# A change to a kernel

A Trainium2 kernel in raw Bass. Each change is traced through the code before it is run; then its result is given, and at the end why.

## The inputs

From the reference program:

~~~python
D_MODEL = 1024
BATCH = 1
SEQ = 1024
DEPTH = 2
N_MIXERS = 2
N_ATTN_LAYERS = (DEPTH + 1) // 2
N_POOL_LAYERS = DEPTH // 2
N_HEADS = 8
HEAD_DIM = D_MODEL // (2 * N_HEADS)
V_DIM = 2 * HEAD_DIM
QK_WIDTH = 2 * N_HEADS * HEAD_DIM
ROT_DIM = HEAD_DIM // 4
ROPE_THETA = 500000.0
Q_BLOCK = 128
SUBLN_EPS = 1e-5
POOL_WINDOWS = (2, 4, 8, 16)
N_POOL_GROUPS = len(POOL_WINDOWS)
POOL_GROUP_DIM = D_MODEL // N_POOL_GROUPS
N_GROUPS = 4
EXPERTS_PER_GROUP = 8
N_EXPERTS = N_GROUPS * EXPERTS_PER_GROUP
TOP_K = 2
D_EXPERT = D_MODEL // 2
MOE_BLOCK = 128
ROUTER_BIAS_SCALE = 0.01
DEEPNORM_ALPHA = (2 * DEPTH) ** 0.25
DEEPNORM_BETA = (8 * DEPTH) ** -0.25
LN_EPS = 1e-5
CHUNK = 64
EPS = 1e-6
ROPE_THETA_2 = 10000.0
RET_HEADS = 4
RET_HEAD_DIM = 64
RET_WIDTH = RET_HEADS * RET_HEAD_DIM
MLA_HEADS = 8
MLA_NOPE = 64
MLA_ROPE = 32
MLA_V = 64
MLA_WIDTH = MLA_HEADS * MLA_V
MLA_Q_RANK = 256
MLA_KV_RANK = 128
GLA_HEADS = 4
GLA_DK = 32
GLA_DV = 64
GLA_KWIDTH = GLA_HEADS * GLA_DK
def setup_inputs(seed=0):
    out = dict(first_inputs(seed))
    for name, value in second_inputs(seed + 1).items():
        if name != "x":
            out[name + "_2"] = value
    return out
def setup_inputs(seed=0):
    import zlib
    import numpy as np
    out = dict(_drawn_inputs(seed))
    spreads = {}
    factors = {'attn_lk1': 3.566,
     'attn_lq2': 4.2,
     'attn_sub_g': 4.379,
     'pool_scale': 6.112,
     'moe_b_grp_router': 6.973,
     'moe_b_exp_router': 5.045,
     'norm_w_2': 6.9,
     'ada_b_2': 2.87,
     'mla_q_norm_2': 8.0,
     'w_uq_2': 2.723,
     'mla_kv_norm_2': 8.0,
     'gla_b_g2_2': 8.0,
     'gla_norm_2': 8.0,
     'final_norm_2': 2.874}
    for name, (base, spread) in spreads.items():
        noise = np.random.default_rng([zlib.crc32(name.encode()), seed]).standard_normal(out[name].shape)
        drawn = base * np.exp(spread * noise) if base else spread * noise
        out[name] = jnp.asarray(drawn.astype(out[name].dtype))
    for name, factor in factors.items():
        out[name] = (out[name] * factor).astype(out[name].dtype)
    return out
~~~

## The kernel

This version passes the check below. Parts that the changes do not touch are left out, as marked.

~~~python
import math
from contextlib import ExitStack
import numpy as np
import concourse.bass as bass
from concourse import mybir
F32 = mybir.dt.float32
I32 = mybir.dt.int32
ALU = mybir.AluOpType
ACT = mybir.ActivationFunctionType
AX = mybir.AxisListType
P = 128
SEQ = 1024
D = 1024
TILES = SEQ // P
KC = D // P
# ... lines 16 to 19 left out
QKV = 3 * D
# ... lines 21 to 26 left out
GROUPS, PER_GROUP = 4, 8
EXPERTS = GROUPS * PER_GROUP
DE = D // 2
OVER = 2 * SEQ // P
BLOCKS = EXPERTS + OVER
BCOLS = BLOCKS + 2
POOL_WINDOWS = (2, 4, 8, 16)
PG = D // len(POOL_WINDOWS)
# ... lines 35 to 47 left out
NCHUNK = 6
CW = IN_COLS // NCHUNK
def constant_parts():
    p = np.arange(P)[:, None]
    c = np.arange(P)[None, :]
    f = np.float32
    parts = {
        "ident": (p == c).astype(f),
        "causal": np.where(c > p, f(NEG), f(0)),
        "chunked": np.where((c >= CH) & (p < CH), f(NEG), f(0)),
        "before": (p < c).astype(f),
        "iota": np.broadcast_to(np.arange(P, dtype=f), (P, P)),
        "token": (p + P * np.arange(TILES)[None, :]).astype(f),
    }
    inv = f(500000.0) ** (-np.arange(0, ROT, 2, dtype=f) / f(ROT))
    ang = np.arange(SEQ, dtype=f)[:, None] * inv[None, :].astype(f)
# ... lines 64 to 72 stand in the diff
    parts["decay"] = (np.exp(lg[None, :, None] * np.abs(i - j)) * scale).reshape(P, -1)
    head = 2 * np.arange(2)[None, :, None] + (np.arange(P) // RD)[:, None, None]
    parts["rqw"] = np.exp(lg[head] * (np.arange(P)[None, None, :] % CH + 1.0)).reshape(P, -1)
    parts["rkw"] = np.exp(lg[None, :] * (CH - 1.0 - np.arange(P)[:, None] % CH)) * scale
    parts["ra"] = np.exp(CH * lg[head[:, :, 0]])
    parts["rbd"] = (p // RD == c // RD).astype(f)
    parts["gbd"] = (p // GDK == np.arange(GH * GDV)[None, :] // GDV).astype(f)
    parts["ghead"] = (p // GDK == np.arange(GH)[None, :]).astype(f)
# ... lines 81 to 86 stand in the diff
    def __enter__(self):
        self.stack = ExitStack()
        self.sems = []
        return self
    def sb(self, name, shape, dt=F32):
        return self.stack.enter_context(self.nc.sbuf_tensor(f"{self.name}_{name}", shape, dt))
    def ps(self, name, shape):
        return self.stack.enter_context(self.nc.psum_tensor(f"{self.name}_{name}", shape, F32))
    def sem(self, name):
        s = self.nc.alloc_semaphore(f"{self.name}_{name}")
        self.sems.append(s)
        return s
    def __exit__(self, *exc):
        self.stack.close()
        if exc[0] is None:
            self.nc.clear_and_free_semaphores(self.sems)
            self.nc.all_engine_barrier()
class Chain:
    def __init__(self, eng, sem, base=0):
        self.eng, self.sem, self.base, self.n = eng, sem, base, 0
    def __call__(self, ins):
        self.n += 1
        ins.then_inc(self.sem, 1)
        return ins
    def wait(self):
        self.eng.wait_ge(self.sem, self.base + self.n)
def rows(ap, i):
    return ap[i * P:(i + 1) * P, :] if isinstance(i, int) else ap[bass.ds(i * P, P), :]
def load_columns(eng, w, src, c, width, ready):
    s = slice(c * width, (c + 1) * width)
    eng.dma_start(w[:, :, s], src[:, s].rearrange("(k p) n -> p k n", p=P)).then_inc(ready, 16)
# ... lines 118 to 120 left out
def phase_qkv(nc, K, x, w_qkv, qkv, y=None):
    with Phase(nc, "qkv") as ph:
# ... lines 123 to 129 left out
        w_in = [ph.sem(f"w_in{c}") for c in range(NCHUNK)]
        x_in, tp_ready, xT_ready = (ph.sem(n) for n in ("x_in", "tp_ready", "xT_ready"))
        acc_ready, row_ready, stored, rope = (ph.sem(n) for n in ("acc_ready", "row_ready", "stored", "rope"))
        rot_done, zero_set, zeroed = ph.sem("rot_done"), ph.sem("zero_set"), ph.sem("zeroed")
        zero = ph.sb("zero", [P, D])
        with nc.Block() as block:
# ... lines 136 to 159 left out
            def _(pe):
                with pe.Fori(0, TILES) as i:
# ... lines 162 to 168 left out
                    for c in range(NCHUNK):
                        pe.wait_ge(w_in[c], 16)
# ... lines 171 to 208 left out
def phase_attention(nc, K, name, q, k, v, out, maps, dk, dv, mask, scale, lam_parts=None, sub_g=None):
# ... lines 210 to 214 left out
    with Phase(nc, name) as ph:
# ... lines 216 to 224 left out
        qk_in, v_in, tp_ready, tp_copied, s_ready, exp_done, bias_ready, a_ready, o_ready, o_done, stored, own = (
            ph.sem(n) for n in ("qk_in", "v_in", "tp_ready", "tp_copied", "s_ready", "exp_done", "bias_ready",
                                "a_ready", "o_ready", "o_done", "stored", "own"))
        out_ready = o_done
        if diff:
            lq = ph.sb("lq", [P, 4, HD])
            lt = ph.sb("lt", [P, 2, HD])
            ls = ph.sb("ls", [P, 4])
# ... lines 233 to 236 left out
            l_in, l_sum, l_exp, ms_ready, rstd_ready, normed = (
                ph.sem(n) for n in ("l_in", "l_sum", "l_exp", "ms_ready", "rstd_ready", "normed"))
            out_ready = normed
        with nc.Block() as block:
            @block.sync
            def _(sp):
# ... lines 243 to 251 left out
                if diff:
                    for n, part in enumerate(lam_parts):
                        sp.dma_start(lq[:, n, :], part.partition_broadcast(P)).then_inc(l_in, 16)
                    sp.dma_start(gsub[:, :], sub_g.partition_broadcast(P)).then_inc(l_in, 16)
# ... lines 256 to 311 left out
            def _(act):
# ... lines 313 to 315 left out
                if diff:
                    act.wait_ge(l_sum, 1)
                    act.activation(ls[:, 2:4], ls[:, 0:2], ACT.Exp).then_inc(l_exp, 1)
                with act.Fori(0, HEADS) as h:
                    g = 0
                    def copy_group(dst, n, rows_):
                        nonlocal g
                        act.wait_ge(tp_ready, G * h + g + 1)
                        act.copy(dst, tp[0:rows_, g % 2, 0:n, :]).then_inc(tp_copied, 1)
# ... lines 325 to 343 left out
            def _(dve):
# ... lines 345 to 347 left out
                if diff:
# ... lines 349 to 354 left out
                    dve.reduce_sum(ls[:, 0:2], lt[:, :, :], axis=AX.X).then_inc(l_sum, 1)
# ... lines 356 to 427 left out
def with_constants(nc, stack, consts, body):
    parts = constant_parts()
    width = sum(a.shape[1] for a in parts.values())
    held = stack.enter_context(nc.sbuf_tensor("constants", [P, width], F32))
    K, at = {}, 0
    for name, a in parts.items():
        K[name] = held[:, at:at + a.shape[1]]
        at += a.shape[1]
    SETTLED.append(nc.alloc_semaphore("settled"))
    with Phase(nc, "load") as ph:
        loaded = ph.sem("loaded")
# ... lines 439 to 444 left out
def diff_attention(nc, K, qkv, lam_parts, sub_g, mix):
    def heads(base, width, ap=None):
        return lambda h: (ap if ap is not None else qkv)[:, bass.ds(h * width + base, width)].rearrange("(t p) c -> p t c", p=P)
    phase_attention(nc, K, "diff", heads(0, VD), heads(D, VD), heads(2 * D, VD), heads(0, VD, mix), 2, HD, VD,
# ... lines 449 to 453 left out
    dve.scalar_tensor_tensor(out[:, :], out[:, :], rstd[:, 0:1], gb[:, 1, :], ALU.mult, ALU.add).then_inc(h_ready, 1)
def layer_norm_steps(dve, ch, r, stats, mv, ms_ready):
    for c in range(2):
        ch(dve.bn_stats(stats[:, c, :], r[:, c * HALF:(c + 1) * HALF]))
    ch.wait()
    settle(dve)
# ... lines 460 to 466 stand in the diff
        wr = ph.sb("wr", [P, KC, NL])
        br = ph.sb("br", [P, NL])
        gb = ph.sb("gb", [P, 2, D])
        xin, res, r, hn = (ph.sb(n, [P, D]) for n in ("x", "res", "r", "hn"))
        xT, hT = ph.sb("xT", [P, KC, P]), ph.sb("hT", [P, KC, P])
# ... lines 472 to 476 left out
        w_in = [ph.sem(f"w_in{c}") for c in range(2)]
        small_in, x_in, res_in, tp_ready, tp_copied, acc_ready, r_ready = (ph.sem(n) for n in (
            "small_in", "x_in", "res_in", "tp_ready", "tp_copied", "acc_ready", "r_ready"))
        ms_ready, rstd_ready, h_ready, lg_ready, lg_done, stored, own = (ph.sem(n) for n in (
            "ms_ready", "rstd_ready", "h_ready", "lg_ready", "lg_done", "stored", "own"))
        with nc.Block() as block:
            @block.sync
            def _(sp):
                sp.dma_start(xin[:, :], mix[0:P, :]).then_inc(x_in, 16)
                for c in range(2):
                    load_columns(sp, w, w_out, c, HALF, w_in[c])
                sp.dma_start(res[:, :], h_in[0:P, :]).then_inc(res_in, 16)
                for n, row in enumerate((g, b)):
                    sp.dma_start(gb[:, n, :], row.partition_broadcast(P)).then_inc(small_in, 16)
                sp.dma_start(wr[:, :, 0:GROUPS], w_gr.rearrange("(k p) n -> p k n", p=P)).then_inc(small_in, 16)
# ... lines 492 to 497 stand in the diff
                    sp.wait_ge(r_ready, 2 * i + 4)
                    sp.dma_start(res[:, :], rows(h_in, i + 1)).then_inc(res_in, 16)
                    sp.wait_ge(h_ready, i + 1)
                    sp.dma_start(rows(h_out, i), hn[:, :]).then_inc(stored, 16)
                turn(0, 2)
                with sp.Fori(1, TILES - 1) as i:
                    turn(i, 4 * i)
                sp.wait_ge(h_ready, TILES)
                sp.dma_start(rows(h_out, TILES - 1), hn[:, :]).then_inc(stored, 16)
                sp.wait_ge(stored, 16 * (TILES + 1))
            @block.tensor
            def _(pe):
                def transposes(src, n):
                    for bnk in range(2):
                        pe.wait_ge(tp_copied, 2 * n + bnk + 1)
                        for k in range(4):
                            last = nc.tensor.transpose(tp[:, bnk, k, :], src[:, (4 * bnk + k) * P:(4 * bnk + k + 1) * P], K["ident"])
                        last.then_inc(tp_ready, 1)
                def product(i, c):
                    pe.wait_ge(w_in[c], 16)
# ... lines 518 to 522 left out
                def route(i, copied):
# ... lines 524 to 545 left out
                pe.wait_ge(small_in, 16 * 6)
# ... lines 547 to 553 left out
            def _(act):
                act.sem_inc(tp_copied, 1)
                act.sem_inc(tp_copied, 1)
                def copies(dst, n):
                    for bnk in range(2):
                        act.wait_ge(tp_ready, 2 * n + bnk + 1)
                        act.copy(dst[:, 4 * bnk:4 * bnk + 4, :], tp[:, bnk, :, :]).then_inc(tp_copied, 1)
# ... lines 561 to 568 left out
            def _(dve):
# ... lines 570 to 585 left out
                def put_logits(i):
                    dve.wait_ge(lg_ready, i + 1)
                    dve.tensor_tensor(logits[:, bass.ds(i, 1), :], lg[:, 0:1, 0:NL], br[:, :].unsqueeze(1), ALU.add).then_inc(lg_done, 1)
                dve.wait_ge(small_in, 16 * 6)
# ... lines 590 to 601 left out
def phase_route(nc, K, name, logits, gates, dest_i, tok_i, blk_i, pairs_i):
    T = TILES
    NL = GROUPS + EXPERTS
    with Phase(nc, name) as ph:
# ... lines 606 to 617 left out
        A = ph.sb("A", [P, T, 2, P])
# ... lines 619 to 627 left out
        own, m_ready, ranked, exp_in, exp_out, ab_ready, tok_ready = (ph.sem(n) for n in (
            "own", "m_ready", "ranked", "exp_in", "exp_out", "ab_ready", "tok_ready"))
        with nc.Block() as block:
# ... lines 631 to 639 left out
                nc.tensor.matmul(pr[:, :, :], K["before"], M[:, :, :], start=True, stop=False)
# ... lines 641 to 649 left out
            def _(dve):
# ... lines 651 to 727 left out
                for t in range(T):
                    for c, (s, b) in enumerate(((s1, b1), (s2, b2))):
                        ch(dve.tensor_scalar(A[:, t, c, :], K["iota"], s[:, t:t + 1], None, ALU.is_equal))
# ... lines 731 to 742 left out
                step(dve.reduce_sum(bexp[:, EXPERTS:BCOLS], over[:, :, :], axis=AX.X))
                step(dve.tensor_copy(bexp[:, 0:EXPERTS], K["iota"][:, 0:EXPERTS]))
                step(dve.tensor_copy(blk_i[:, :], bexp[:, :]))
                ts(sevens[:, :], sevens[:, :], 2.0, ALU.mult)
                ts(sevens[:, :], sevens[:, :], tot[:, 0:1], ALU.is_lt)
                step(dve.reduce_sum(tot[:, 1:2], sevens[:, :], axis=AX.X))
                ts(tot[:, 1:2], tot[:, 1:2], float(EXPERTS // 2), ALU.add)
# ... lines 750 to 760 stand in the diff
        sg, hh = ph.sb("sg", [P, DE]), ph.sb("hh", [P, DE])
        hT = ph.sb("hT", [P, FC, P])
        ysb = ph.sb("y", [P, 2, D])
        tp = ph.ps("tp", [P, 2, 4, P])
# ... lines 765 to 772 stand in the diff
        y_ready, y_done = ph.sem("y_ready"), ph.sem("y_done")
        stored = [ph.sem(f"stored{u}") for u in range(2)]
        def pairs(eng):
            return eng.value_load(pairs_i[0:1, 0:1], min_val=EXPERTS // 2, max_val=BLOCKS // 2)
        with nc.Block() as block:
# ... lines 778 to 792 stand in the diff
                def gather(b, u):
                    pool.tensor_copy(idx[:, u, :], tok_i[:, bass.ds(b, 1)] if not isinstance(b, int) else tok_i[:, b:b + 1]).then_inc(idx_ready, 1)
                    pool.wait_ge(idx_ready, b + 1)
                    settle(pool)
                    pool.indirect_dma_start(out=xg[:, u, :], out_offset=None, in_=h,
                                            in_offset=bass.IndirectOffsetOnAxis(ap=idx[:, u, :], axis=0)).then_inc(x_in, 16)
                gather(0, 0)
                with pool.Fori(0, n) as p:
# ... lines 801 to 807 left out
            def _(pe):
# ... lines 809 to 819 left out
                with pe.Fori(0, n) as p:
                    for u in range(2):
                        b = 2 * p + u
                        pe.wait_ge(gu_in[u], 32 * p + 32)
# ... lines 824 to 836 left out
                        pe.wait_ge(d_in[u], 16 * p + 16)
# ... lines 838 to 845 left out
            def _(act):
# ... lines 847 to 854 left out
                with act.Fori(0, n) as p:
                    for u in range(2):
# ... lines 857 to 862 left out
                        act.dma_start(y[bass.ds(b * P, P), :], ysb[:, u, :]).then_inc(stored[u], 16)
# ... lines 864 to 883 left out
def phase_combine(nc, K, name, h, y, gates, dest_i, g, b, out):
    with Phase(nc, name) as ph:
# ... lines 886 to 891 left out
        small_in, idx_ready, scaled, used, ms_ready, rstd_ready, h_ready, own = (
            ph.sem(n) for n in ("small_in", "idx_ready", "scaled", "used", "ms_ready", "rstd_ready", "h_ready", "own"))
        h_in, y_in, stored = ([ph.sem(f"{n}{u}") for u in range(2)] for n in ("h_in", "y_in", "stored"))
        PAIRS = TILES // 2
        with nc.Block() as block:
            @block.sync
            def _(sp):
                def load(i, u):
                    sp.dma_start(hin[:, u, :], rows(h, i)).then_inc(h_in[u], 16)
# ... lines 901 to 905 left out
                for n, row in enumerate((g, b)):
                    sp.dma_start(gb[:, n, :], row.partition_broadcast(P)).then_inc(small_in, 16)
# ... lines 908 to 918 left out
            def _(pool):
                pool.memset(half[:, :], -0.5).then_inc(rstd_ready, 1)
                pool.wait_ge(rstd_ready, 1)
                def gather(i, u):
                    col = slice(i, i + 1) if isinstance(i, int) else bass.ds(i, 1)
                    pool.tensor_copy(idx[:, u, :, :], dest_i[:, :, col]).then_inc(idx_ready, 1)
                    pool.wait_ge(idx_ready, i + 1)
                    settle(pool)
                    for c in range(2):
                        pool.indirect_dma_start(out=yin[:, u, c, :], out_offset=None, in_=y,
                                                in_offset=bass.IndirectOffsetOnAxis(ap=idx[:, u, c, :], axis=0)).then_inc(y_in[u], 16)
# ... lines 930 to 943 left out
            def _(act):
                with act.Fori(0, PAIRS) as p:
                    for u in range(2):
                        i = 2 * p + u
                        act.wait_ge(h_in[u], 16 * p + 16)
# ... lines 949 to 951 left out
            def _(dve):
                dve.wait_ge(small_in, 32)
# ... lines 954 to 956 left out
                with dve.Fori(0, PAIRS) as p:
                    for u in range(2):
# ... lines 959 to 961 left out
                        dve.wait_ge(y_in[u], 32 * p + 32)
                        ch(dve.scalar_tensor_tensor(r[:, u, :], yin[:, u, 0, :], gates[:, 0, bass.ds(i, 1)], r[:, u, :], ALU.mult, ALU.add))
                        ch.wait()
                        dve.scalar_tensor_tensor(r[:, u, :], yin[:, u, 1, :], gates[:, 1, bass.ds(i, 1)], r[:, u, :],
                                                 ALU.mult, ALU.add).then_inc(used, 1)
                        dve.wait_ge(used, i + 1)
# ... lines 968 to 974 stand in the diff
    with Phase(nc, "pool") as ph:
        w = ph.sb("w", [P, KC, D])
        wg = ph.sb("wg", [P, NG, CG, PG])
        lsb = ph.sb("ls", [P, D])
        xin = ph.sb("x", [P, D])
# ... lines 980 to 985 stand in the diff
        up = ph.ps("up", [P, 2, HALF])
        yp = ph.ps("yp", [P, 2, HALF])
        w_in_s, small_in, x_in, tp_ready, tp_copied, u_ready, u_copied, p_ready, y_ready, y_done, stored, own, padded = (
            ph.sem(n) for n in ("w_in", "small_in", "x_in", "tp_ready", "tp_copied", "u_ready", "u_copied", "p_ready",
                                "y_ready", "y_done", "stored", "own", "padded"))
        with nc.Block() as block:
            @block.sync
            def _(sp):
                sp.dma_start(xin[:, :], h[0:P, :]).then_inc(x_in, 16)
                for k in range(KC):
                    sp.dma_start(w[:, k, :], w_in[k * P:(k + 1) * P, :]).then_inc(w_in_s, 16)
# ... lines 997 to 1002 stand in the diff
                for g in range(NG):
                    sp.wait_ge(y_done, 2 + TILES // 2 * (g + 1))
                    sp.dma_start(mix[:, g * PG:(g + 1) * PG].rearrange("(t p) c -> p t c", p=P), ysb[:, :, :]).then_inc(stored, 16)
                sp.wait_ge(stored, 16 * NG)
            @block.tensor
            def _(pe):
                with pe.Fori(0, TILES) as i:
                    pe.wait_ge(x_in, 16 * i + 16)
                    for b in range(2):
                        pe.wait_ge(tp_copied, 2 * i + b + 1)
                        for k in range(4):
# ... lines 1014 to 1020 stand in the diff
                        pe.wait_ge(u_copied, 2 * ct + c + 1)
                        for k in range(KC):
                            last = nc.tensor.matmul(up[:, c, :], w[:, k, ct * P:(ct + 1) * P], hT[:, k, c * HALF:(c + 1) * HALF],
                                                    start=(k == 0), stop=(k == KC - 1))
                        last.then_inc(u_ready, 1)
                def outputs(g):
                    pe.wait_ge(p_ready, CG * (g + 1))
                    for t in range(TILES):
                        if t % 2 == 0:
                            pe.wait_ge(y_done, TILES // 2 * g + t // 2 + 1)
                        for k in range(CG):
                            last = nc.tensor.matmul(yp[:, t // 2 % 2, t % 2 * PG:(t % 2 + 1) * PG], pT[:, k, t * P:(t + 1) * P],
                                                    wg[:, g, k, :], start=(k == 0), stop=(k == CG - 1))
# ... lines 1034 to 1037 left out
                for g in range(NG):
                    if g + 1 < NG:
# ... lines 1040 to 1044 left out
            def _(act):
                act.sem_inc(tp_copied, 2)
                act.sem_inc(u_copied, 2)
                with act.Fori(0, TILES) as i:
                    for b in range(2):
                        act.wait_ge(tp_ready, 2 * i + b + 1)
                        act.activation(hT[:, 4 * b:4 * b + 4, bass.ds(i * P, P)], tp[:, b, :, :], ACT.Copy).then_inc(tp_copied, 1)
                act.wait_ge(padded, 1)
                for ct in range(KC):
                    if ct > 0:
                        act.wait_ge(p_ready, ct)
                    for c in range(2):
                        act.wait_ge(u_ready, 2 * ct + c + 1)
                        act.copy(u[:, PADW + c * HALF:PADW + (c + 1) * HALF], up[:, c, :]).then_inc(u_copied, 1)
            @block.vector
            def _(dve):
                ch = Chain(dve, own)
                ch(dve.memset(s[:, :, 0:PADW], 0.0))
                dve.memset(u[:, 0:PADW], 0.0).then_inc(padded, 1)
                ch.wait()
                dve.wait_ge(padded, 1)
                dve.sem_inc(y_done, 2)
                def window(ct):
                    g = ct // CG
                    dve.wait_ge(u_copied, 2 * ct + 4)
                    src, step, n = u[:, :], 1, 0
                    while step < POOL_WINDOWS[g]:
# ... lines 1072 to 1078 stand in the diff
                    dve.tensor_tensor(pT[:, ct % CG, :], s[:, n % 2, PADW:], u[:, PADW:], ALU.subtract).then_inc(p_ready, 1)
                    dve.wait_ge(p_ready, ct + 1)
                def outputs(g):
                    if g > 0:
                        dve.wait_ge(stored, 16 * g)
                    for t in range(0, TILES, 2):
# ... lines 1085 to 1091 stand in the diff
                    outputs(g)
                    if g + 1 < NG:
                        window(CG * (g + 1))
                        window(CG * (g + 1) + 1)
def phase_modulation(nc, K, name, c, ada_w, ada_b, norm_w, mod):
    with Phase(nc, name) as ph:
        w = ph.sb("w", [P, KC, 3 * D])
        cs = ph.sb("c", [P, KC])
        cb = ph.sb("cb", [P, KC, P])
        bb = ph.sb("bb", [P, 3 * D])
        nw = ph.sb("nw", [P, D])
        acc = ph.ps("acc", [P, NCHUNK, HALF])
        w_in, c_in, b_in, c_ready, c_act, acc_ready, own = (ph.sem(n) for n in (
            "w_in", "c_in", "b_in", "c_ready", "c_act", "acc_ready", "own"))
        with nc.Block() as block:
            @block.sync
            def _(sp):
                with nc.allow_non_contiguous_dma(reason="one column of c"):
                    sp.dma_start(cs[:, :], c.rearrange("o (k p) -> p (o k)", p=P)).then_inc(c_in, 16)
                for k in range(KC):
                    sp.dma_start(w[:, k, :], ada_w[k * P:(k + 1) * P, :]).then_inc(w_in, 16)
                sp.dma_start(bb[:, :], ada_b.partition_broadcast(P)).then_inc(b_in, 16)
                sp.dma_start(nw[:, :], norm_w.partition_broadcast(P)).then_inc(b_in, 16)
                sp.wait_ge(w_in, 16 * KC)
# ... lines 1116 to 1122 left out
            def _(pe):
                pe.wait_ge(c_ready, 1)
                for k in range(KC):
                    pe.wait_ge(w_in, 16 * KC)
# ... lines 1127 to 1145 left out
def phase_angles(nc, K, positions, tabs):
# ... lines 1147 to 1151 left out
    with Phase(nc, "angles") as ph:
# ... lines 1153 to 1156 left out
        p_in, own, r_ready, t_ready = (ph.sem(n) for n in ("p_in", "own", "r_ready", "t_ready"))
# ... lines 1158 to 1191 left out
def phase_project(nc, K, name, x, w_in, q_norm, w_uq, kv_norm, w_ukv, mod, tabs, proj, mq, mk, mkv):
    AB = 3
    with Phase(nc, name) as ph:
# ... lines 1195 to 1211 left out
        w_ready = [ph.sem(f"w_in{c}") for c in range(NCHUNK)]
# ... lines 1213 to 1215 left out
        (small_in, x_in, x_sq, h_step, h_ready, tp_ready, tp_copied, acc_ready, row_copied, ms_ready, lr_ready,
         lat_ready, lt_ready, latT_ready, lp_ready, lp_copied, row_done, row_stored, mla_done, mla_stored, own) = (
            ph.sem(n) for n in names)
        col = {n: row[:, a:b] for n, (a, b) in COLS.items()}
        with nc.Block() as block:
            @block.sync
            def _(sp):
# ... lines 1223 to 1225 left out
                sp.dma_start(ln[:, 0:MQR], q_norm.partition_broadcast(P)).then_inc(small_in, 16)
                sp.dma_start(ln[:, MQR:], kv_norm.partition_broadcast(P)).then_inc(small_in, 16)
                sp.dma_start(wq[:, :, :], w_uq.rearrange("(k p) n -> p k n", p=P)).then_inc(small_in, 16)
                sp.dma_start(wkv[:, :], w_ukv).then_inc(small_in, 16)
# ... lines 1230 to 1235 left out
                def store_mla(i):
                    sp.wait_ge(mla_done, i + 1)
                    for dst, src in ((mq, q_sb), (mk, k_sb), (mkv, kv_sb)):
                        sp.dma_start(rows(dst, i), src[:, :, :].rearrange("p h c -> p (h c)")).then_inc(mla_stored, 16)
# ... lines 1240 to 1281 left out
            def _(pe):
# ... lines 1283 to 1302 left out
                def latents(i):
                    pe.wait_ge(small_in, 64)
# ... lines 1305 to 1334 left out
            def _(act):
# ... lines 1336 to 1355 left out
                def latent_chunks(i):
                    act.wait_ge(mla_stored, 48 * i + 48)
                    for c in range(4):
                        act.wait_ge(lp_ready, 4 * i + c + 1)
                        dst = q_sb if c < 2 else kv_sb
                        n = MH // 2
                        act.copy(dst[:, c % 2 * n:(c % 2 + 1) * n, :],
                                 lp[:, c % 2, 0:n * dst.shape[-1]].rearrange("p (h c) -> p h c", h=n)).then_inc(lp_copied, 1)
# ... lines 1364 to 1386 left out
            def _(dve):
# ... lines 1388 to 1402 left out
                def first_part(i, base):
# ... lines 1404 to 1423 left out
                    dve.wait_ge(small_in, 64)
# ... lines 1425 to 1456 left out
def phase_mix_out(nc, K, name, proj, mla_o, x, w_g2, b_g2, gla_norm, w_out, mod, final_norm, out):
    final = final_norm is not None
    with Phase(nc, name) as ph:
# ... lines 1460 to 1492 left out
        S = {n: ph.sem(n) for n in (
# ... lines 1494 to 1500 left out
        with nc.Block() as block:
            @block.sync
            def _(sp):
# ... lines 1504 to 1521 left out
                sp.dma_start(g2[:, :], w_g2).then_inc(S["small_in"], 16)
                with nc.allow_non_contiguous_dma(reason="one bias per partition"):
                    sp.dma_start(bg[:, :], b_g2.rearrange("o (p a) -> p (o a)", a=1)).then_inc(S["small_in"], 16)
                sp.dma_start(gn[:, :], gla_norm.partition_broadcast(P)).then_inc(S["small_in"], 16)
                if final:
                    sp.dma_start(fn[:, :], final_norm.partition_broadcast(P)).then_inc(S["small_in"], 16)
                for k in range(KC):
                    sp.dma_start(w[:, k, :], w_out[k * P:(k + 1) * P, :]).then_inc(S["w_in"], 16)
# ... lines 1530 to 1540 left out
            def _(pool):
# ... lines 1542 to 1546 left out
                pool.wait_ge(S["small_in"], 64 if final else 48)
# ... lines 1548 to 1570 left out
            def _(pe):
                T, M = nc.tensor.transpose, nc.tensor.matmul
                def open_tile(i):
# ... lines 1574 to 1580 left out
                    pe.wait_ge(S["small_in"], 64 if final else 48)
# ... lines 1582 to 1589 left out
                def mixed_transposes(i):
# ... lines 1591 to 1595 left out
                    pe.wait_ge(S["w_in"], 16 * KC)
# ... lines 1597 to 1651 left out
            def _(act):
# ... lines 1653 to 1666 left out
                def gates(i):
# ... lines 1668 to 1696 left out
            def _(dve):
# ... lines 1698 to 1700 left out
                def residual(i, c):
# ... lines 1702 to 1710 left out
                    if c == 1:
                        ch.wait()
                        if final:
# ... lines 1714 to 1717 left out
                            dve.tensor_scalar(fs[:, 1:2], fs[:, 0:1], 1.0 / D, RMS_EPS, ALU.mult, ALU.add).then_inc(S["fs_ready"], 1)
# ... lines 1719 to 1805 left out
                dve.wait_ge(S["small_in"], 64 if final else 48)
                dve.wait_ge(S["pool_own"], 4)
                tile(0)
                with dve.Fori(1, TILES) as i:
# ... lines 1810 to 1813 left out
def program(nc, A, consts, out):
    def scratch(name, *shape):
        return nc.dram_tensor(f"scratch_{name}", shape, F32, kind="Internal").ap()
    qkv, mix, y = scratch("qkv", SEQ, QKV), scratch("mix", SEQ, D), scratch("y", BLOCKS * P, D)
    h = [scratch(f"h{n}", SEQ, D) for n in range(4)]
    proj, mla_o, x1 = scratch("proj", SEQ, IN_COLS), scratch("mla_o", SEQ, MH * MV), scratch("x1", SEQ, D)
    mq, mk, mkv = scratch("mq", SEQ, MH * MQ), scratch("mk", SEQ, MH * MQ), scratch("mkv", SEQ, MH * (NOPE + MV))
    with ExitStack() as stack:
        def held(name, shape, dt=F32):
            return stack.enter_context(nc.sbuf_tensor(name, shape, dt))
        logits = held("logits", [P, TILES, GROUPS + EXPERTS])
        gates, dest_i = held("gates", [P, 2, TILES]), held("dest_i", [P, 2, TILES], I32)
        tok_i, blk_i, pairs_i = held("tok_i", [P, BCOLS], I32), held("blk_i", [P, BCOLS], I32), held("pairs_i", [P, 1], I32)
# ... lines 1827 to 1845 stand in the diff
            for l in range(2):
                r = slice(l, l + 1)
                phase_modulation(nc, K, f"mod{l}", A["c_2"], A["ada_w_2"][l], A["ada_b_2"][r, :], A["norm_w_2"][r, :], mod)
                phase_project(nc, K, f"project{l}", src, A["w_in_2"][l], A["mla_q_norm_2"][r, :], A["w_uq_2"][l],
                              A["mla_kv_norm_2"][r, :], A["w_ukv_2"][l], mod, tabs, proj, mq, mk, mkv)
                mla_attention(nc, K, f"mla{l}", mq, mk, mkv, mla_o)
                phase_mix_out(nc, K, f"mixout{l}", proj, mla_o, src, A["gla_w_g2_2"][l], A["gla_b_g2_2"][r, :],
                              A["gla_norm_2"][r, :], A["w_out_2"][l], mod,
                              A["final_norm_2"].rearrange("(a n) -> a n", a=1) if l == 1 else None, out[0] if l == 1 else x1)
                src = x1
        with_constants(nc, stack, consts, body)
_INS = ["x", "attn_w_qkv", "attn_w_o", "attn_lq1", "attn_lk1", "attn_lq2", "attn_lk2", "attn_sub_g", "pool_w_in",
        "pool_w_grp", "pool_scale", "pool_w_out", "ln_g", "ln_b", "moe_w_grp_router", "moe_b_grp_router",
        "moe_w_exp_router", "moe_b_exp_router", "moe_w_gate", "moe_w_up", "moe_w_down", "c_2", "positions_2",
        "norm_w_2", "ada_w_2", "ada_b_2", "w_in_2", "mla_q_norm_2", "w_uq_2", "mla_kv_norm_2", "w_ukv_2",
        "gla_w_g2_2", "gla_b_g2_2", "gla_norm_2", "w_out_2", "final_norm_2"]
def kernel(**inputs):
    import concourse.bacc as bacc
    from concourse.bass_utils import run_bass_kernel_spmd
    nc = bacc.Bacc("TRN2", target_bir_lowering=False, num_devices=1)
    arrays, args = {}, {}
    for name in _INS:
        a = np.ascontiguousarray(inputs[name])
        arrays[f"in_{name}_dram"] = a
        args[name] = nc.dram_tensor(f"in_{name}_dram", a.shape, mybir.dt.from_np(a.dtype), kind="ExternalInput").ap()
# ... lines 1871 to 1876 stand in the diff
    return r.results[0]["out_0_dram"]
~~~

## The check

Each version is built for the chip and then run in the instruction-level simulator with its race detector on. The run must end, and the outputs must be finite and agree with the reference within bounds. A version can fail by a data race, a semaphore race, a deadlock, NaN or inf, wrong values, a read of memory that it has not written, or a refusal by the build. The simulator fills memory that was never written with NaN and refuses most reads of bytes that still belong to an earlier tile.

## Change 1, to the kernel above

~~~diff
--- before.py
+++ after.py
@@ -64,9 +64,6 @@
     for name, t in (("rcos", np.cos(ang)), ("rsin", np.sin(ang))):
         parts[name] = t.astype(f).reshape(TILES, P, ROT // 2).transpose(1, 0, 2).reshape(P, -1)
     parts["inv"] = np.broadcast_to(f(10000.0) ** (-np.arange(RD // 2, dtype=f) / f(RD // 2)), (P, RD // 2))
-    t = np.arange(SEQ)
-    parts["invcount"] = np.concatenate(
-        [np.broadcast_to((1.0 / np.minimum(t + 1, w)).astype(f), (P, SEQ)) for w in POOL_WINDOWS], axis=1)
     lg = np.log1p(-np.exp2(-5.0 - np.arange(RH, dtype=f))).astype(np.float64)
     j, i = np.arange(P)[:, None, None] % CH, np.arange(CH)[None, None, :]
     scale = RD ** -0.5
@@ -81,6 +78,9 @@
     parts["scan"] = np.broadcast_to((np.arange(P) % CH != 0).astype(f), (P, P))
     parts["past"] = (np.arange(CH)[None, :] >= p % CH).astype(f)
     return {n: np.ascontiguousarray(a, dtype=f) for n, a in parts.items()}
+def inverse_counts():
+    t = np.arange(SEQ)
+    return np.stack([1.0 / np.minimum(t + 1, w) for w in POOL_WINDOWS]).astype(np.float32).reshape(1, -1)
 class Phase:
     def __init__(self, nc, name):
         self.nc, self.name = nc, name
@@ -460,7 +460,7 @@
     ch(dve.bn_aggr(mv[:, :], stats[:, :, :]))
     ch.wait()
     dve.tensor_scalar(mv[:, 1:2], mv[:, 1:2], LN_EPS, None, ALU.add).then_inc(ms_ready, 1)
-def phase_out_norm(nc, K, name, mix, w_out, h_in, g, b, w_gr, b_gr, w_er, b_er, h_out, logits):
+def phase_out_norm(nc, K, name, mix, w_out, h_in, g, b, w_gr, b_gr, w_er, b_er, h_out, logits, weights=None):
     NL = GROUPS + EXPERTS
     with Phase(nc, name) as ph:
         w = ph.sb("w", [P, KC, D])
@@ -492,6 +492,8 @@
                 sp.dma_start(wr[:, :, GROUPS:NL], w_er.rearrange("(k p) n -> p k n", p=P)).then_inc(small_in, 16)
                 sp.dma_start(br[:, 0:GROUPS], b_gr.partition_broadcast(P)).then_inc(small_in, 16)
                 sp.dma_start(br[:, GROUPS:NL], b_er.partition_broadcast(P)).then_inc(small_in, 16)
+                if weights is not None:
+                    weights.load_first(sp)
                 def turn(i, transposed):
                     sp.wait_ge(tp_ready, transposed)
                     sp.dma_start(xin[:, :], rows(mix, i + 1)).then_inc(x_in, 16)
@@ -750,11 +752,29 @@
                 step(dve.tensor_copy(pairs_i[:, :], tot[:, 1:2]))
                 dve.wait_ge(tok_ready, 1)
                 step(dve.tensor_copy(tok_i[:, :], pt[:, :]))
-def phase_experts(nc, K, name, h, w_gate, w_up, w_down, tok_i, blk_i, pairs_i, y):
+class ExpertWeights(Phase):
+    def __init__(self, nc, name, w_gate, w_up, w_down):
+        super().__init__(nc, name)
+        self.sources = (w_gate, w_up), w_down
+    def __enter__(self):
+        super().__enter__()
+        self.wg, self.wu = self.sb("wg", [P, 2, KC, DE]), self.sb("wu", [P, 2, KC, DE])
+        self.wd = self.sb("wd", [P, 2, DE // P, D])
+        self.gu_in, self.d_in = ([self.sem(f"{n}{u}") for u in range(2)] for n in ("gu_in", "d_in"))
+        return self
+    def load_gate_up(self, sp, e, u):
+        for src, dst in zip(self.sources[0], (self.wg, self.wu)):
+            sp.dma_start(dst[:, u, :, :], src[bass.ds(e, 1), :, :].rearrange("o (k p) n -> p (o k) n", p=P)).then_inc(self.gu_in[u], 16)
+    def load_down(self, sp, e, u):
+        sp.dma_start(self.wd[:, u, :, :], self.sources[1][bass.ds(e, 1), :, :].rearrange("o (k p) n -> p (o k) n", p=P)).then_inc(self.d_in[u], 16)
+    def load_first(self, sp):
+        for u in range(2):
+            self.load_gate_up(sp, u, u)
+            self.load_down(sp, u, u)
+def phase_experts(nc, K, name, h, weights, tok_i, blk_i, pairs_i, y):
     FC = DE // P
     with Phase(nc, name) as ph:
-        wg, wu = ph.sb("wg", [P, 2, KC, DE]), ph.sb("wu", [P, 2, KC, DE])
-        wd = ph.sb("wd", [P, 2, FC, D])
+        wg, wu, wd, gu_in, d_in = weights.wg, weights.wu, weights.wd, weights.gu_in, weights.d_in
         idx = ph.sb("idx", [P, 2, 1], I32)
         xg = ph.sb("xg", [P, 2, D])
         xT = ph.sb("xT", [P, KC, P])
@@ -765,8 +785,6 @@
         gp, up = ph.ps("gp", [P, HALF]), ph.ps("up", [P, HALF])
         hp = ph.ps("hp", [P, FC, P])
         yp = ph.ps("yp", [P, 2, HALF])
-        gu_in = [ph.sem(f"gu_in{u}") for u in range(2)]
-        d_in = [ph.sem(f"d_in{u}") for u in range(2)]
         x_in, idx_ready, tp_ready, xT_ready, g_ready, gu_ready, silu_done, h_ready, hp_ready, hT_ready = (
             ph.sem(n) for n in ("x_in", "idx_ready", "tp_ready", "xT_ready", "g_ready", "gu_ready", "silu_done",
                                 "h_ready", "hp_ready", "hT_ready"))
@@ -778,15 +796,14 @@
             @block.sync
             def _(sp):
                 n = pairs(sp)
-                with sp.Fori(0, n) as p:
+                with sp.Fori(1, n) as p:
                     for u in range(2):
                         b = 2 * p + u
                         e = sp.value_load(blk_i[0:1, bass.ds(b, 1)], min_val=0, max_val=EXPERTS - 1)
                         sp.wait_ge(gu_ready, b + 1)
-                        for src, dst in ((w_gate, wg), (w_up, wu)):
-                            sp.dma_start(dst[:, u, :, :], src[bass.ds(e, 1), :, :].rearrange("o (k p) n -> p (o k) n", p=P)).then_inc(gu_in[u], 16)
+                        weights.load_gate_up(sp, e, u)
                         sp.wait_ge(y_ready, 2 * b + 2)
-                        sp.dma_start(wd[:, u, :, :], w_down[bass.ds(e, 1), :, :].rearrange("o (k p) n -> p (o k) n", p=P)).then_inc(d_in[u], 16)
+                        weights.load_down(sp, e, u)
             @block.gpsimd
             def _(pool):
                 n = pairs(pool)
@@ -968,7 +985,7 @@
                         layer_norm_steps(dve, ch, r[:, u], stats[:, u], mv[:, u], ms_ready)
                         dve.wait_ge(stored[u], 16 * p + 16)
                         affine(dve, ch, r[:, u], mv[:, u], gb, rstd[:, u], rstd_ready, i, hn[:, u], h_ready)
-def phase_pool(nc, K, h, w_in, w_grp, ls, mix):
+def phase_pool(nc, K, h, w_in, w_grp, ls, counts, mix):
     PADW = 16
     NG = len(POOL_WINDOWS)
     CG = PG // P
@@ -980,6 +997,7 @@
         hT = ph.sb("hT", [P, KC, SEQ])
         u = ph.sb("u", [P, PADW + SEQ])
         s = ph.sb("s", [P, 2, PADW + SEQ])
+        inv_count = ph.sb("inv_count", [P, NG, SEQ])
         pT = ph.sb("pT", [P, CG, SEQ])
         ysb = ph.sb("y", [P, TILES, PG])
         tp = ph.ps("tp", [P, 2, 4, P])
@@ -997,6 +1015,7 @@
                 for g in range(NG):
                     sp.dma_start(wg[:, g, :, :], w_grp[g].rearrange("(k p) n -> p k n", p=P)).then_inc(small_in, 16)
                 sp.dma_start(lsb[:, :], ls.partition_broadcast(P)).then_inc(small_in, 16)
+                sp.dma_start(inv_count[:, :, :], counts.partition_broadcast(P)).then_inc(small_in, 16)
                 with sp.Fori(0, TILES - 1) as i:
                     sp.wait_ge(tp_ready, 2 * i + 2)
                     sp.dma_start(xin[:, :], rows(h, i + 1)).then_inc(x_in, 16)
@@ -1014,7 +1033,7 @@
                             last = nc.tensor.transpose(tp[:, b, k, :], xin[:, (4 * b + k) * P:(4 * b + k + 1) * P], K["ident"])
                         last.then_inc(tp_ready, 1)
                 pe.wait_ge(w_in_s, 16 * KC)
-                pe.wait_ge(small_in, 16 * (NG + 1))
+                pe.wait_ge(small_in, 16 * (NG + 2))
                 pe.wait_ge(tp_copied, 2 + 2 * TILES)
                 def channels(ct):
                     for c in range(2):
@@ -1072,7 +1091,7 @@
                         ch(dve.tensor_tensor(s[:, n % 2, PADW:], src[:, PADW:], src[:, PADW - step:PADW + SEQ - step], ALU.add))
                         ch.wait()
                         src, step, n = s[:, n % 2, :], 2 * step, n + 1
-                    ch(dve.tensor_tensor(s[:, n % 2, PADW:], src[:, PADW:], K["invcount"][:, g * SEQ:(g + 1) * SEQ], ALU.mult))
+                    ch(dve.tensor_tensor(s[:, n % 2, PADW:], src[:, PADW:], inv_count[:, g, :], ALU.mult))
                     ch.wait()
                     if ct % CG == 0 and g > 0:
                         dve.wait_ge(y_ready, TILES // 2 * g)
@@ -1085,7 +1104,7 @@
                         dve.wait_ge(y_ready, TILES // 2 * g + t // 2 + 1)
                         dve.tensor_tensor(ysb[:, t:t + 2, :], yp[:, t // 2 % 2, :].rearrange("p (a c) -> p a c", a=2),
                                           lsb[:, g * PG:(g + 1) * PG].unsqueeze(1).to_broadcast([P, 2, PG]), ALU.mult).then_inc(y_done, 1)
-                dve.wait_ge(small_in, 16 * (NG + 1))
+                dve.wait_ge(small_in, 16 * (NG + 2))
                 window(0)
                 window(1)
                 for g in range(NG):
@@ -1827,19 +1846,19 @@
         mod, tabs = held("mod", [P, 3, D]), held("tabs", [P, 2, TILES, RD // 2])
         def moe_layer(K, l, mix_w, h_in, h_mid, h_out):
             r = slice(l, l + 1)
-            phase_out_norm(nc, K, f"out{l}", mix, mix_w, h_in, A["ln_g"][l, 0:1, :], A["ln_b"][l, 0:1, :],
-                           A["moe_w_grp_router"][l], A["moe_b_grp_router"][r, :], A["moe_w_exp_router"][l],
-                           A["moe_b_exp_router"][r, :], h_mid, logits)
-            phase_route(nc, K, f"route{l}", logits, gates, dest_i, tok_i, blk_i, pairs_i)
-            phase_experts(nc, K, f"experts{l}", h_mid, A["moe_w_gate"][l], A["moe_w_up"][l], A["moe_w_down"][l],
-                          tok_i, blk_i, pairs_i, y)
+            with ExpertWeights(nc, f"weights{l}", A["moe_w_gate"][l], A["moe_w_up"][l], A["moe_w_down"][l]) as weights:
+                phase_out_norm(nc, K, f"out{l}", mix, mix_w, h_in, A["ln_g"][l, 0:1, :], A["ln_b"][l, 0:1, :],
+                               A["moe_w_grp_router"][l], A["moe_b_grp_router"][r, :], A["moe_w_exp_router"][l],
+                               A["moe_b_exp_router"][r, :], h_mid, logits, weights)
+                phase_route(nc, K, f"route{l}", logits, gates, dest_i, tok_i, blk_i, pairs_i)
+                phase_experts(nc, K, f"experts{l}", h_mid, weights, tok_i, blk_i, pairs_i, y)
             phase_combine(nc, K, f"combine{l}", h_mid, y, gates, dest_i, A["ln_g"][l, 1:2, :], A["ln_b"][l, 1:2, :], h_out)
         def body(K):
             x = A["x"][0]
             phase_qkv(nc, K, x, A["attn_w_qkv"][0], qkv, y)
             diff_attention(nc, K, qkv, [A[f"attn_{n}"] for n in ("lq1", "lk1", "lq2", "lk2")], A["attn_sub_g"], mix)
             moe_layer(K, 0, A["attn_w_o"][0], x, h[0], h[1])
-            phase_pool(nc, K, h[1], A["pool_w_in"][0], A["pool_w_grp"][0], A["pool_scale"], mix)
+            phase_pool(nc, K, h[1], A["pool_w_in"][0], A["pool_w_grp"][0], A["pool_scale"], A["inverse_counts"], mix)
             moe_layer(K, 1, A["pool_w_out"][0], h[1], h[2], h[3])
             phase_angles(nc, K, A["positions_2"], tabs)
             src = h[3]
@@ -1871,6 +1890,8 @@
     packed = np.concatenate(list(constant_parts().values()), axis=1)
     arrays["consts_dram"] = packed
     consts = nc.dram_tensor("consts_dram", packed.shape, F32, kind="ExternalInput").ap()
+    arrays["counts_dram"] = inverse_counts()
+    args["inverse_counts"] = nc.dram_tensor("counts_dram", arrays["counts_dram"].shape, F32, kind="ExternalInput").ap()
     out = nc.dram_tensor("out_0_dram", (1, SEQ, D), F32, kind="ExternalOutput").ap()
     program(nc, args, consts, out)
     r = run_bass_kernel_spmd(nc, [arrays], core_ids=[0])
~~~

### Trace

1. The diff, hunk by hunk.
- `constant_parts` loses `invcount`, 4 x 1024 columns. `inverse_counts()` returns a (1, 4096) float32 array.
- `phase_out_norm` takes `weights` and calls `weights.load_first(sp)` after its `small_in` loads.
- `ExpertWeights(Phase)` owns `wg`, `wu`, `wd`, `gu_in[2]`, `d_in[2]`. `phase_experts` borrows them and its own copies go.
- The SP loop of experts becomes `Fori(1, n)`.
- `phase_pool` takes `counts`, adds `inv_count` [P, 4, 1024] and one DMA on `small_in`. Two waits go from NG+1 to NG+2, and the multiply reads `inv_count[:, g, :]`.
- `moe_layer` wraps out_norm, route and experts in the weights scope. `kernel` adds `counts_dram` and `args["inverse_counts"]`.

2. Constants. `with_constants` takes width and names from `constant_parts()`, and `packed` concatenates the same dictionary, so both shrink by 4096 columns. The one printed reader of `K["invcount"]` is the multiply in `window`, and it is changed. Values are still 1/min(t+1, w), cast to float32. The flat order is g*1024 + t, as before.

3. Does everything fit with the weights held longer? Per partition `wg` and `wu` are 2*8*512*4 = 32 KiB each, and `wd` is 2*4*1024*4 = 32 KiB, so 96 KiB. In out_norm the printed buffers are `w` 32, `gb` 8, four rows 16, `xT` and `hT` 8, `wr` and `br` about 1.3: 65 KiB. The constants come to roughly 8 KiB, `mod` 12, `tabs` 2, and logits and tables a few. The sum is near 185 KiB of the roughly 208 that the Trainium skill's SBUF page gives as usable, leaving well over 5 KiB for small left-out items. Route adds `A` at 8 KiB plus small tables in place of out_norm's 65. Experts holds the same 96 KiB as before. In pool the printed sum with `inv_count` (16 KiB) is near 128 KiB. Space is no obstacle.

4. Are the preloaded experts the right ones? `load_first` puts expert 0 in slot 0 and expert 1 in slot 1. Route writes `bexp[:, 0:EXPERTS]` from `K["iota"][:, 0:EXPERTS]` and copies `bexp` to `blk_i`, so blocks 0 and 1 always belong to experts 0 and 1. The minimum of `pairs` is EXPERTS // 2 = 16, so pair 0 always runs. The weights are external inputs and do not depend on routing.

5. Semaphores of the weights. `load_first` gives `gu_in[u]` two increments of 16 and `d_in[u]` one. PE at p=0 waits for 32 and 16, each the full sum, so every preload has landed before use. At p=1, b=2: SP waits `gu_ready >= 3`, loads slot 0, and `gu_in[0]` climbs to 64; PE waits 32*1+32 = 64. `d_in[0]` reaches 32; PE waits 16*1+16 = 32. At the last p = n-1 the values are 32n and 16n, matching again.

6. Does skipping p=0 lose a needed wait? The removed waits are `gu_ready >= 1`, `>= 2` and `y_ready >= 2`, `>= 4`. Before the change these had to pass before any weights arrived, so initial credits of at least 2 and 4 had to be present; their lines are left out. At b=2 the waits are 3 and 6, beyond the credits by one block, which means block 0 has finished with slot 0. The wait numbers still use b = 2p + u, so nothing shifts.

7. Could the longer lifetime race? The tensors are entered before out_norm's, closed after experts, and the scopes nest, so no byte is shared with a buffer inside. The previous phase ends in `all_engine_barrier()` before SP issues the preload. Earlier DMAs into or out of pool's buffers: pool's store finishes under `sp.wait_ge(stored, 16 * NG)`, and its loads are waited on.

8. Semaphore clears. `Phase.__exit__` clears only `self.sems`; out_norm's list lacks `gu_in` and `d_in`, so a preload still in flight across that exit keeps its counts. The weights' clear comes after the experts phase's barrier, when PE has waited for 32n and 16n and no DMA is outstanding. The names `weights0` and `weights1` differ. The second layer allocates again, and each earlier phase has cleared its own semaphores in `Phase.__exit__`, so its counts start at zero, as the first wait of 32 needs.

9. New DMAs on SP in out_norm. They precede `turn(0, 2)` and add no wait, so they delay tile 1's `xin` only by time. `small_in` still receives six increments against `16 * 6`. Each gate load is 128 x 8 runs of 2 KiB; even split over 16 engines this is far below 65,535 descriptors. Subscripts are `bass.ds(e, 1)` with e = 0 or 1, an in-range constant slice; e itself goes through the same expression with a register.

10. Pool's `small_in`: four `wg`, one `lsb`, one `inv_count` make 6 x 16 = 96, and both printed waits ask 16*(4+2) = 96. DVE waits before `window(0)`, the first reader of `inv_count`. The later `window` calls follow on the same engine. A shared count is safe since the wait asks for the whole sum.

11. Shape of the new DMA: destination `inv_count[:, :, :]` is [128, 4, 1024], while `counts.partition_broadcast(P)` comes from (1, 4096). Both name 4096 contiguous words per partition, so a transfer in order is right, row g at g*1024. Does the builder insist on equal dimension lists? `store_mla` rearranges its source to "p (h c)" before a DMA, which hints at care about shapes. The printed rows do not state a rule, and the Trainium skill does not say. This stays the one open point, a possible build refusal.

12. The multiply itself: `s` [P, 1024], `src` [P, 1024] and `inv_count[:, g, :]` [P, 1024] in float32 SBUF, all from partition 0, legal on VectorE and in one quadrant. Groups 0 to 3 map to windows 2, 4, 8, 16, the stack order.

13. Weighing. Counts, lifetimes, experts and space all agree. The riskiest new access is PE's read of preloaded weights at p=0, closed by `pe.wait_ge(gu_in[u], 32 * p + 32)` and `pe.wait_ge(d_in[u], 16 * p + 16)`. The remaining doubt is the differing dimension lists of the `inv_count` load, which would show at build. The forecast is a pass.

Verdict before the run: it passes the check (chance of passing: 75 in 100).

### Result

The version passed the check.

## Why change 1 passed

A near version deadlocked:

~~~text
DeadlockException: Deadlock detected!
simulate(): machine quiescent with 5 timeline(s) still parked — deadlock:
  The program has branches, so an instruction said to be still to come may never run.
  Core 0: PE is stuck at I-9417 (FusedRegOps, just before kernel.py:846): experts0_gu_in0 (Sem105) is 0 and must be >= 32. Nothing found on this core adds to it under that name.
  Core 0: PL is stuck at I-9413 (FusedRegOps, just before kernel.py:813): experts0_tp_ready (Sem111) is 2 and must be >= 4. PE I-2160 (Matmult, kernel.py:833) would add 1, but comes 22 instructions after I-9417, where PE is stuck; 3 more instructions would add to it.
[cut]
~~~

From that version to this one:

~~~diff
--- before.py
+++ after.py
@@ -786,6 +786,4 @@
         hp = ph.ps("hp", [P, FC, P])
         yp = ph.ps("yp", [P, 2, HALF])
-        gu_in = [ph.sem(f"gu_in{u}") for u in range(2)]
-        d_in = [ph.sem(f"d_in{u}") for u in range(2)]
         x_in, idx_ready, tp_ready, xT_ready, g_ready, gu_ready, silu_done, h_ready, hp_ready, hT_ready = (
             ph.sem(n) for n in ("x_in", "idx_ready", "tp_ready", "xT_ready", "g_ready", "gu_ready", "silu_done",
~~~

The place most likely to break is the handover of semaphores. The loads now increment `self.gu_in[u]` and `self.d_in[u]` of `ExpertWeights`, while PE waits inside `phase_experts` on the local names `gu_in[u]` and `d_in[u]`. The line that joins them is `wg, wu, wd, gu_in, d_in = weights.wg, weights.wu, weights.wd, weights.gu_in, weights.d_in`, and it holds only because the two old allocations are gone.

The near version kept `gu_in = [ph.sem(f"gu_in{u}") for u in range(2)]` and its `d_in` twin below that line. Python then rebinds both names to fresh semaphores of the phase. The message shows it: PE waits for `experts0_gu_in0` to reach 32, finds 0, and "Nothing found on this core adds to it under that name". That the pool's wait on `experts0_tp_ready` is a consequence of PE's stop is likely: PE's next increments lie behind it.

In the passing version `load_first` gives slot u two gate/up increments and one down increment, so `pe.wait_ge(gu_in[u], 32 * p + 32)` and `pe.wait_ge(d_in[u], 16 * p + 16)` are met in full at p = 0. Slots 0 and 1 hold experts 0 and 1, as `bexp[:, 0:EXPERTS]` copied from the iota requires. The deciding rule, that the waited object must be the incremented one, comes from the code and the message.

On a chip. No chip run of this version is shown, and a pass in the simulator leaves that open.

The trace in hindsight. The forecast was right. Step 5 decided it by matching increments to PE's waits, with step 1 noting that experts' own copies go; it did not spell out that leaving them would rebind the names.

The removed waits alone do not carry step 6's "initial credits of at least 2 and 4 had to be present". The old trip b = 0 forces only 1 on `gu_ready` and 2 on `y_ready`; block 0 could supply the rest for b = 1. Its claim that block 0 has left slot 0 also rests on credit lines left out.

Step 3's "near 128 KiB" for pool recounts to about 124.2.

Step 11's doubt is settled for this build: the `inv_count` load was accepted and its values passed. Step 7 does not cover the attention phase, whose lines are left out.

To carry over. When a change moves semaphores from a phase to a longer-lived object, check that every wait uses the very object the moved loads increment, and that no old allocation below the borrowing line rebinds the name.
